# A change to a kernel

A Trainium2 kernel in raw Bass. Each change is traced through the code before it is run; then its result is given, and at the end why.

## The inputs

From the reference program:

~~~python
D_MODEL = 2048
BATCH = 1
SEQ = 256
DEPTH = 1
DEC_BATCH = 8
DEC_SEQ = 8
PAST_LEN = 2048
PAGE_SIZE = 128
MIX_WIDTH = D_MODEL
POOL_WIDTH = MIX_WIDTH // 2
POOL_WINDOWS = (2, 4, 8, 16)
POOL_GROUP = POOL_WIDTH // len(POOL_WINDOWS)
POOL_BUF = max(POOL_WINDOWS) - 1
RWKV_WIDTH = MIX_WIDTH - POOL_WIDTH
HEAD_DIM = 64
N_HEADS = RWKV_WIDTH // HEAD_DIM
DECAY_LORA = 64
AAA_LORA = 64
GATE_LORA = 160
SHIFT_WIDTH = 3 * RWKV_WIDTH + DECAY_LORA + AAA_LORA + GATE_LORA
PROJ_WIDTH = POOL_WIDTH + SHIFT_WIDTH
LNX_EPS = 64e-5
RMS_EPS = 1e-6
N_EXPERTS = 16
N_EXPERT_GROUPS = 4
EXPERTS_PER_GROUP = N_EXPERTS // N_EXPERT_GROUPS
TOP_K = 2
GROUP_SCORE_K = 2
D_EXPERT = D_MODEL // 2
MOE_BLOCK = 128
kernel_name = "hybrid_pool_rwkv7_moe_adaln_step"
~~~

The reference program's inputs, by name, type and shape:

~~~text
x_prompt: float32 [1, 256, 2048]
x_sample: float32 [8, 8, 2048]
state_wkv: float32 [1, 8, 16, 64, 64]
state_pool: float32 [1, 8, 15, 1024]
state_shift: float32 [1, 8, 3360]
c_prompt: float32 [1, 2048]
c_sample: float32 [8, 2048]
w_ada: float32 [1, 2048, 12288]
b_ada: float32 [1, 12288]
norm1_g: float32 [1, 2048]
norm2_g: float32 [1, 2048]
w_in: float32 [1, 2048, 4384]
w_pool: float32 [1, 4, 256, 256]
pool_scale: float32 [1, 1024]
mu_shift: float32 [1, 3360]
w0: float32 [1, 1024]
w2: float32 [1, 64, 1024]
a0: float32 [1, 1024]
a2: float32 [1, 64, 1024]
g2: float32 [1, 160, 1024]
k_k: float32 [1, 1024]
k_a: float32 [1, 1024]
r_k: float32 [1, 1024]
lnx_w: float32 [1, 1024]
lnx_b: float32 [1, 1024]
w_out: float32 [1, 2048, 2048]
w_router: float32 [2048, 16]
b_router: float32 [16]
w_gate: float32 [1, 16, 2048, 1024]
w_up: float32 [1, 16, 2048, 1024]
w_down: float32 [1, 16, 1024, 2048]
final_g: float32 [2048]
~~~

## The kernel

This version passes the check below. Parts that the changes do not touch are left out, as marked.

~~~python
from contextlib import ExitStack
import concourse.bass as bass
from concourse import mybir
from concourse.alu_op_type import AluOpType as ALU
ACT = mybir.ActivationFunctionType
AX = mybir.AxisListType
F32 = mybir.dt.float32
I32 = mybir.dt.int32
U32 = mybir.dt.uint32
P = 128
D = 2048
KT = D // P
NP_TOK, NB, NL = 256, 8, 8
T = NP_TOK + NB * NL
TILES = [(0, 128), (128, 128), (256, 64)]
NC9 = 1 + NB
# ... lines 17 to 19 left out
RW = 1024
HD = 64
PAIRS = RW // P
SH = 3 * RW + 64 + 64 + 160
PROJ = PW + SH
C = 64
NCH = T // C
EXT = BUF + NP_TOK
EXTS = BUF + NL
ZS = 1 + NL
ZW = 1 + NP_TOK + NB * ZS
# ... lines 31 to 37 left out
DECAY = 0.6065306597126334
K_MU, K_W0, K_A0, K_KK, K_KA, K_RK, K_LW, K_LB = 0, 3, 4, 5, 6, 7, 8, 9
# ... lines 40 to 42 left out
SH_A, SC_A, GT_A, SH_M, SC_M, GT_M = (k * KT for k in range(6))
def at(first, n=1):
    return slice(first, first + n) if isinstance(first, int) else bass.ds(first, n)
def earlier(eng, sem, turns, each=1):
    if not isinstance(turns, int) or turns > 0:
        eng.wait_ge(sem, turns * each)
class Order:
    def __init__(self, eng, sem, base=0):
        self.eng, self.sem, self.base, self.n = eng, sem, base, 0
    def did(self, ins):
        self.n += 1
        ins.then_inc(self.sem, 1)
        return ins
    def settle(self):
        self.eng.wait_ge(self.sem, self.base + self.n)
# ... lines 58 to 70 left out
def build(nc, A, O):
    ctx = ExitStack()
    with ctx:
# ... lines 74 to 80 left out
        PS = ctx.enter_context(nc.psum_tensor("PS", [P, 8, 512], F32))
        ident = sb("ident", [P, P])
        eps = sb("eps", [P, 2])
        PT = sb("PT", [P, P])
# ... lines 85 to 88 left out
        ring = sb("ring", [P, 6 * UNIT])
# ... lines 90 to 103 stand in the diff
        prep = ExitStack()
# ... lines 105 to 110 left out
        past_pe, past_ve, past_pool = (sem(n) for n in "past_pe past_ve past_pool".split())
# ... lines 112 to 119 left out
def phase_a(nc, A, O, sb, sem, sc, G):
    PS, ident, eps, PT, bT, adaT, silT = (G[k] for k in "PS ident eps PT bT adaT silT".split())
    hT, wbuf, abuf, sprevT, spT, onesb, onesd, asum = (G[k] for k in "hT wbuf abuf sprevT spT onesb onesd asum".split())
# ... lines 123 to 133 left out
        gs = G["gs"]
# ... lines 135 to 215 left out
            def turn(i):
                pe.wait_ge(ada_copied, i + 1)
                ada_turn(nc, PS[:, 3, :], asum, ident).then_inc(ada_mm, 1)
# ... lines 219 to 265 left out
            def ada_store(i):
                ve.wait_ge(ada_mm, i + 1)
                nc.vector.tensor_reduce(asum4[:, :, :], ada_parts(PS[:, 3, :]), AX.X, ALU.add).then_inc(ada_red, 1)
                ve.wait_ge(ada_red, i + 1)
                nc.vector.tensor_tensor(adaT[:, at(i * 4, 4), :], asum4[:, :, :],
                                        bT[:, at(i * 4, 4)].unsqueeze(2).broadcast_to([P, 4, NC9]),
                                        ALU.add).then_inc(ada_psum_free, 1)
# ... lines 273 to 321 left out
def modulate(nc, ve, o, hT, gs, sh, here=None, done=None):
    for k0 in range(0, KT, 4):
# ... lines 324 to 332 left out
        if done is not None:
            ve.sem_inc(done, 1)
def ext_prompt(e, k0=0, n=NP_TOK):
# ... lines 336 to 343 stand in the diff
    PS, ident, eps, PT, bT, adaT, silT, catT = (G[k] for k in "PS ident eps PT bT adaT silT catT".split())
    hT, wbuf, abuf, sprevT, spT, onesb, onesd, asum = (
        G[k] for k in "hT wbuf abuf sprevT spT onesb onesd asum".split())
    w_in, w_ada, ld_w = G["w_in"], G["w_ada"], G["ld_w"]
    past_pe, past_ve, past_pool = G["past_pe"], G["past_ve"], G["past_pool"]
    shift_out = G["shift_out"]
    W = [PS[:, 4 + b, :] for b in range(4)]
    with ExitStack() as es:
# ... lines 352 to 354 left out
        EW = EXT + NB * EXTS
        sraw, s0t, sfin, sout = (t(n, [P, NB, C]) for n in "sraw s0t sfin sout".split())
        ext, sa, sb_ = (x_[:, :, :].rearrange("p b i -> p (b i)")[:, 0:EW] for x_ in (sout, s0t, sfin))
# ... lines 358 to 361 left out
        late = t("late", [P, 2048])
# ... lines 363 to 373 stand in the diff
        lz, lzd = t("lz", [P, ZW]), bv
        w2a2, g2a, g2b = t("w2a2", [P, 2, P]), t("g2a", [P, P]), t("g2b", [P, P])
        pc, pomk = t("pc", [P, 10]), t("pomk", [P, 1])
# ... lines 377 to 382 stand in the diff
        ptok = bk[:, :, :, :].rearrange("p c x t -> p (c x t)")[:, 0:512]
# ... lines 384 to 392 stand in the diff
         ld_lora, ld_sraw, ld_a2) = s(
            "k_iota k_masks k_zero pre_mm pre_ev w_used pool_in pooled_ok t_pool2 t_pt ptok_ok ld_wp "
# ... lines 395 to 407 stand in the diff
        shrow = abuf[0:NC9].rearrange("p u k n -> p (u k n)")
# ... lines 409 to 415 left out
        UBASE = [len(range(j, NPRE, 3)) for j in range(3)]
        span = lambda b, n: PS[:, 4 + b:4 + b + (n + 511) // 512, :].rearrange("p b n -> p (b n)")[:, 0:n]
        half = [slice(C * h, C * h + C) for h in range(2)]
        cut = lambda x_: x_.rearrange("p (c t) -> p c t", t=C)
        def mix_out(act, g):
            act.wait_ge(t_pool, g + 1)
            for m_ in range(2):
                m = nc.scalar.activation(catT[:, 2 * g + m_, :], W[m_][:, 0:T], ACT.Copy,
                                         scale=PT[:, R_PS + 2 * g + m_:R_PS + 2 * g + m_ + 1])
            m.then_inc(mix_ev, 1)
        def masks(ve, o):
            ve.wait_ge(k_iota, 6)
            tt, ts = nc.vector.tensor_tensor, nc.vector.tensor_scalar
# ... lines 429 to 437 left out
            for n in range(6):
                o.settle()
                o.did(ts(mf[:, 0:C], mx[:, 0:C], float(2 ** n), None, ALU.is_ge))
                o.did(ts(mg[:, 0:C], mx[:, 0:C], float(2 ** (n + 1)), None, ALU.is_lt))
# ... lines 442 to 449 stand in the diff
                o.did(tt(lvl_n[:, n, :], mf[:, 0:C], mg[:, 0:C], ALU.mult))
# ... lines 451 to 458 left out
        def _(sp):
# ... lines 460 to 486 left out
            for dst, r0, nr in (("shift_p", 0, 1), ("shift_s", 1, NB)):
                sp.dma_start(O[dst][0], shrow[r0:r0 + nr, 0:SH]).then_inc(shift_out, 16)
        @block.gpsimd
        def _(pool):
# ... lines 491 to 494 left out
            for h in range(2):
# ... lines 496 to 507 stand in the diff
                nc.gpsimd.memset(rc[:, g, w - 1:], 1.0 / w)
# ... lines 509 to 513 left out
            nc.gpsimd.dma_start(g2b[0:32, :], A["g2"][0, P:160, 0:P]).then_inc(ld_lora, 16)
            nc.gpsimd.dma_start(g2a[:, :], A["g2"][0, 0:P, 0:P]).then_inc(ld_lora, 16)
            nc.gpsimd.dma_start(w2a2[0:64, 0, :], A["w2"][0, :, 0:P]).then_inc(ld_lora, 16)
            nc.gpsimd.dma_start(w2a2[64:P, 1, :], A["a2"][0, :, 0:P]).then_inc(ld_lora, 16)
            nc.gpsimd.dma_start(sraw[:, :, :], state_in[0:P]).then_inc(ld_sraw, 16)
            for hf in range(2):
                pool.wait_ge(ptok_ev, hf + 1)
                pool.dma_start(O["pool_p"][0, 0, :, 512 * hf:512 * hf + 512], ptok[C - BUF:C, :]).then_inc(out_p, 16)
                pool.dma_start(O["pool_s"][0, :, BUF - NL:BUF, 512 * hf:512 * hf + 512], ptok[C:P, :]).then_inc(out_p, 16)
# ... lines 523 to 529 stand in the diff
                o.did(nc.gpsimd.tensor_copy(inv[:, :, :], irep))
                for h, r in enumerate(half):
                    o.settle()
                    pool.sem_inc(past_pool, 1)
                    o.did(nc.gpsimd.tensor_copy(invt[r, :, h, :], irep[r]))
# ... lines 535 to 556 stand in the diff
                    nc.gpsimd.dma_start(g2b[0:32, :], A["g2"][0, P:160, at(n * P, P)]).then_inc(ld_lora, 16)
                    nc.gpsimd.dma_start(g2a[:, :], A["g2"][0, 0:P, at(n * P, P)]).then_inc(ld_lora, 16)
                    nc.gpsimd.dma_start(w2a2[0:64, 0, :], A["w2"][0, :, at(n * P, P)]).then_inc(ld_lora, 16)
                    nc.gpsimd.dma_start(w2a2[64:P, 1, :], A["a2"][0, :, at(n * P, P)]).then_inc(ld_lora, 16)
                    pool.wait_ge(t_s0, i + 1)
                    nc.gpsimd.dma_start(sraw[:, :, :], state_in[at(n * P, P)]).then_inc(ld_sraw, 16)
# ... lines 563 to 583 left out
            pool.wait_ge(out_w, 16 * 5 * PAIRS)
            pool.wait_ge(out_p, 16 * 5)
        @block.tensor
        def _(pe):
            def project(j, k, i):
# ... lines 589 to 595 stand in the diff
                if k == 0:
                    pe.wait_ge(G["s_wo"][j], 16)
                    pe.wait_ge(z_done, i + 1)
                elif k == KT - 2:
                    pe.wait_ge(fin, i)
# ... lines 601 to 639 left out
            def ada(i, ch, u):
                pe.wait_ge(ld_a2[u], 16 * (2 * i + ch + 1))
                if u == 0:
                    earlier(pe, a_red, 2 * i + ch)
                ada_half(nc, PS[:, 3, :], silT, abuf, u).then_inc(a_half, 1)
            def turn(i, ch):
                pe.wait_ge(a_cp, 2 * i + ch + 1)
                ada_turn(nc, PS[:, 3, :], asum, ident).then_inc(a_turn, 1)
            def pair(i, last):
                units = iter([(j, k) for j in (1, 0, 2) for k in range(KT - 1)] if last else
                             [(j, k) for j in (1, 0, 2) for k in range(KT)])
                def fill(n):
                    for _, (j, k) in zip(range(n), units):
                        if last:
                            mixed(j, k, i)
                        else:
                            project(j, k, i)
# ... lines 657 to 664 left out
                nc.tensor.matmul(W[2][:, 0:T], w2a2[:, 1, :], lwa[:, :], start=True, stop=True).then_inc(l_a, 1)
                earlier(pe, ln_ev, i, 2)
                nc.tensor.matmul(W[3][:, 0:T], g2a[:, :], lg1[:, :], start=True, stop=False)
                nc.tensor.matmul(W[3][:, 0:T], g2b[:, :], lg2[:, :], start=False, stop=True).then_inc(l_g, 1)
                ada(i, 0, 0)
                pe.wait_ge(sq_ok, i + 1)
                pe.wait_ge(s0_ev, i + 1)
# ... lines 672 to 697 stand in the diff
                m.then_inc(t_mm, 1)
                def each(bank, left, right, start, stop):
                    for c in range(NCH):
                        for h, r in enumerate(half):
                            m = nc.tensor.matmul(W[bank][r, c * C:(c + 1) * C], left(c, h), right(c, h),
                                                 start=(start and c == 0), stop=(stop and c == NCH - 1),
# ... lines 704 to 737 stand in the diff
                                             s0t[:, b, :], ra[:, 4, h, :, 8 * b:8 * b + 8],
# ... lines 739 to 742 left out
                for h, r in enumerate(half):
                    m = nc.tensor.matmul(W[2][r, 4 * C:5 * C], sgy[:, 1, :], ident[:, r], start=False, stop=False,
                                         skip_group_check=True)
                m.then_inc(t_g, 1)
# ... lines 747 to 753 stand in the diff
                    if c:
# ... lines 755 to 764 left out
                    for x_ in now:
                        for h, r in enumerate(half):
# ... lines 767 to 772 stand in the diff
                    for h, r in enumerate(half):
                        m = nc.tensor.matmul(W[1][r, 0:C], bkt[:, c, r], uv[:, c, r], start=True, stop=True,
                                             skip_group_check=True)
                    m.then_inc(t_st, 1)
                    for x_ in now:
                        for h, r in enumerate(half):
                            m = nc.tensor.matmul(W[3][r, x_ * C:(x_ + 1) * C], uv[:, x_, r], mm[:, x_, h, 0, :],
                                                 start=False, stop=(c == 3), skip_group_check=True)
# ... lines 781 to 793 stand in the diff
                nc.tensor.transpose(W[2][0:C, 0:P], st[:, :], ident[:, :])
# ... lines 795 to 806 stand in the diff
            pair(PAIRS - 1, True)
# ... lines 808 to 814 stand in the diff
                    m.then_inc(t_sh, 1)
# ... lines 816 to 820 left out
        def _(act):
# ... lines 822 to 839 left out
            nc.scalar.copy(ptok[:, :], W[2]).then_inc(ptok_ev, 1)
# ... lines 841 to 843 left out
            act.wait_ge(lzs_ok, 3)
# ... lines 845 to 850 stand in the diff
                    nc.scalar.copy(z3[:, j, 1 + NP_TOK:ZW].rearrange("p (b l) -> p b l", l=ZS)[:, :, 1:ZS],
                                   PS[:, j, NP_TOK:T].rearrange("p (b l) -> p b l", l=NL)).then_inc(z_ev, 1)
                act.wait_ge(t_s0, i + 1)
# ... lines 854 to 858 left out
                m.then_inc(s0_ev, 1)
                act.wait_ge(pc_ok, i + 1)
                act.wait_ge(l_q, i + 1)
                nc.scalar.activation(sg[:, :], W[1][:, 0:T], ACT.Sigmoid, bias=pc[:, K_W0:K_W0 + 1]).then_inc(lev, 1)
# ... lines 863 to 868 stand in the diff
                nc.scalar.activation(rn[:, :], rn[:, :], ACT.Exp, scale=-0.5).then_inc(ss_ev, 1)
# ... lines 870 to 887 stand in the diff
                        earlier(act, a_turn, i, 2)
                    else:
                        act.wait_ge(a_turn, 2 * i + 1)
# ... lines 891 to 899 stand in the diff
                    now = slice(0, 5, 4) if c == 0 else slice(c, c + 1)
                    act.wait_ge(t_g, 4 * i + c + 1)
# ... lines 902 to 917 stand in the diff
            pair(PAIRS - 1, True)
            act.wait_ge(t_sh, 1)
            nc.scalar.copy(shrow[:, 0:16 * P], PS[0:NC9, 3:7, :].rearrange("p b n -> p (b n)")).then_inc(sh_ev, 1)
# ... lines 921 to 924 left out
        def _(ve):
# ... lines 926 to 929 left out
            for q in range(8):
# ... lines 931 to 933 left out
                for n in range(g + 1):
                    dst, lo, d = (sa, sb_)[n % 2], 2 ** (n + 1) - 1, 2 ** n
# ... lines 936 to 951 left out
            for r, (q, n, dst) in enumerate(((8, P, lwa), (9, P, lg1), (10, 32, lg2))):
# ... lines 953 to 966 left out
                                                     op0=ALU.mult, op1=ALU.add))
# ... lines 968 to 981 stand in the diff
                    zc = z3[:, js, 1 + NP_TOK:ZW].rearrange("p j (b l) -> p j b l", l=ZS)
                    o.did(nc.vector.tensor_tensor(zd[:, js, NP_TOK:T].rearrange("p j (b l) -> p j b l", l=NL),
                                                  zc[:, :, :, 0:NL], zc[:, :, :, 1:ZS], ALU.subtract))
                    o.settle()
# ... lines 986 to 992 stand in the diff
                differ(slice(1, 2))
                shifted(1, zk[:, :])
                o.settle()
# ... lines 996 to 1033 stand in the diff
                    m = nc.vector.scalar_tensor_tensor(out=ra[r_, :, h, 1, :], in0=cut(kk[r_, :]), scalar=-1.0,
                                                       in1=cut(lame[r_, :]), op0=ALU.mult, op1=ALU.mult)
# ... lines 1036 to 1044 stand in the diff
                    return nc.vector.copy_predicated(dst, nc_, src)
                ve.wait_ge(t_mm, i + 1)
# ... lines 1047 to 1050 left out
                ve.sem_inc(abd_ok, 1)
                ve.wait_ge(rst, i + 1)
# ... lines 1053 to 1086 stand in the diff
                    nc.vector.tensor_copy(uv[0:C, now, 0:C], cut(W[0][:, 0:T])[0:C, now, :]).then_inc(u_ev, 1)
                    ve.wait_ge(t_st, 4 * i + c + 1)
# ... lines 1089 to 1094 left out
                    if c < 3:
                        ve.wait_ge(st_ok, 4 * i + c + 1)
# ... lines 1097 to 1115 stand in the diff
                o.did(nc.vector.tensor_tensor(yw[:, :], yw[:, :], cse[:, :], ALU.mult))
                o.settle()
                o.did(nc.vector.tensor_scalar(yw[:, :], yw[:, :], PT[:, at(8 * K_LW + i)], PT[:, at(8 * K_LB + i)],
                                              ALU.mult, ALU.add))
                o.settle()
                o.did(nc.vector.tensor_tensor(yw[:, :], yw[:, :], bv[:, :], ALU.add))
                o.settle()
                nc.vector.tensor_tensor(catT[:, at(i + 8), :], yw[:, :].unsqueeze(1), gg[:, :].unsqueeze(1), ALU.mult
                                        ).then_inc(fin, 1)
            def ada_store(i, ch, o, last):
                ve.wait_ge(a_turn, 2 * i + ch + 1)
                o.did(nc.vector.tensor_reduce(a4[:, :, :], ada_parts(PS[:, 3, :]), AX.X, ALU.add))
                o.settle()
                ve.sem_inc(a_red, 1)
                rows = at(32 + 4 * (2 * i + ch), 4)
                o.did(nc.vector.tensor_tensor(adaT[:, rows, :], a4[:, :, :],
                                              bT[:, rows].unsqueeze(2).broadcast_to([P, 4, NC9]), ALU.add))
            pair(0, False)
# ... lines 1134 to 1140 stand in the diff
    x2 = sb("x2", [P, 3, D])
# ... lines 1142 to 1161 left out
     x_ok, p2, w_own, sq_ok, f_own, fin_own) = (
# ... lines 1163 to 1177 left out
    mg = mt("mg", [P, KT, T])
# ... lines 1179 to 1667 left out
            def turned(b):
                ve.wait_ge(t_xt, b + 1)
                for q in range(2):
                    m = nc.vector.tensor_copy(xt[:, 8 * q:8 * q + 8, :].rearrange("p (h m) s -> p m h s", h=2),
                                              PS[:, 6 + q, :].rearrange("p (m h s) -> p m h s", m=4, h=2))
                m.then_inc(xt_ev, 1)
# ... lines 1674 to 1765 left out
def kernel(**inputs):
# ... lines 1767 to 1772 left out
    O = {n: nc.dram_tensor(f"out_{n}", shape, F32, kind="ExternalOutput").ap() for n, shape in OUTPUTS}
# ... lines 1774 to 1776 left out
~~~

## The check

Each version is built for the chip and then run in the instruction-level simulator with its race detector on. The run must end, and the outputs must be finite and agree with the reference within bounds. A version can fail by a data race, a semaphore race, a deadlock, NaN or inf, wrong values, a read of memory that it has not written, or a refusal by the build. The simulator fills memory that was never written with NaN and refuses most reads of bytes that still belong to an earlier tile.

## Change 1, to the kernel above

~~~diff
--- before.py
+++ after.py
@@ -90,14 +90,14 @@
         cut, taken = {}, 0
         for name, shape in (("hT", (KT, T)), ("abuf", (2, KT // 2, 512)), ("sprevT", (27, NB)), ("spT", (8, NB * BUF)),
                             ("asum", (512,)), ("onesb", (P,)), ("onesd", (P,)), ("gs", (KT, NC9)),
-                            ("zs", (NCH, C)), ("gs_", (NCH, C)), ("sgy", (2, C)), ("a4", (4, NC9))):
+                            ("mask_a", (NCH, C)), ("gs_", (NCH, C)), ("sgy", (2, C)), ("a4", (4, NC9))):
             size = 1
             for n in shape:
                 size *= n
             v, taken = ring[:, taken:taken + size], taken + size
             cut[name] = (v if len(shape) == 1 else v.rearrange("p (a b) -> p a b", a=shape[0]) if len(shape) == 2 else
                          v.rearrange("p (a b c) -> p a b c", a=shape[0], b=shape[1]))
-        hT, abuf, sprevT, spT, asum, onesb, onesd, gs, zs, gs_, sgy, a4 = cut.values()
+        hT, abuf, sprevT, spT, asum, onesb, onesd, gs, mask_a, gs_, sgy, a4 = cut.values()
         assert taken <= 4 * UNIT
         wo = ring[:, 4 * UNIT:6 * UNIT].rearrange("p (j k n) -> p j k n", j=4, k=KT)
         wbuf = wo[:, 0:3]
@@ -336,8 +336,8 @@
     return e[:, BUF + k0:BUF + k0 + n]
 def ext_sample(e, k0=BUF, n=NL):
     return e[:, EXT:EXT + NB * EXTS].rearrange("p (b l) -> p b l", l=EXTS)[:, :, k0:k0 + n]
-F_PREP, F_TOK, F_MM, F_LEVEL, F_G, F_U, F_ST, F_SCAN, F_END = 11, 3, 3, 1, 1, 1, 1, 4, 2
-N_DVE, N_POOL = 41, 10
+F_PREP, F_VT, F_TOK, F_Z, F_E, F_G, F_U, F_ST, F_Y, F_SCAN, F_END = 8, 2, 3, 2, 1, 1, 1, 1, 1, 4, 2
+N_DVE, N_POOL = 42, 8
 NPRE = 11
 LEVELS = 5
 def phase_b(nc, A, O, sb, sem, sc, G):
@@ -363,11 +363,10 @@
         wp = late[:, :].rearrange("p (g k n) -> p g k n", g=4, k=2)
         kk, rn, ka, k2, rk, bv, tb, yw = (t(n, [P, T]) for n in "kk rn ka k2 rk bv tb yw".split())
         plast = t("plast", [P, P])
-        mrow, mcol = t("mrow", [P, P], I32), t("mcol", [P, P], I32)
-        mx, mf, mg = t("mx", [P, P], I32), kk[:, 0:P], rn[:, 0:P]
+        mf, mg = kk[:, 0:P], rn[:, 0:P]
         mask_p, mask_s = t("mask_p", [P, P]), t("mask_s", [P, P])
-        lvl_t, lvl_n = t("lvl_t", [P, C], I32), t("lvl_n", [P, 6, C], I32)
-        mask_a, ident2 = t("mask_a", [P, NCH, C]), t("ident2", [P, C])
+        lvl_t, lvl_n = t("lvl_t", [P, 6, C], I32), t("lvl_n", [P, 6, C], I32)
+        ident2 = t("ident2", [P, C])
         bmask, bmask_i = t("bmask", [P, NB]), t("bmask_i", [P, NB], I32)
         rmask = t("rmask", [P, T])
         lwa, lg1, lg2 = t("lwa", [P, T]), t("lg1", [P, T]), t("lg2", [P, T])
@@ -377,6 +376,8 @@
         z3 = t("z3", [P, 3, ZW])
         zr, zk, vp = t("zr", [P, T]), t("zk", [P, T]), t("vp", [P, C + T])
         sg, aa, gg, cs, cse = (t(n, [P, T]) for n in "sg aa gg cs cse".split())
+        cx = ka
+        mrow, mcol, mx = (v[:, 0:P].bitcast(I32) for v in (cs, gg, sg))
         lam, ilam, lame = (t(n, [P, T]) for n in "lam ilam lame".split())
         ra = t("ra", [P, NCH, 2, 2, C])
         bk = t("bk", [P, NCH, 2, C])
@@ -384,9 +385,9 @@
         bkt = late[:, 1280:1920].rearrange("p (c j) -> p c j", c=NCH)
         uv = t("uv", [P, NCH, P])
         mm = late[:, 0:1280].rearrange("p (c h x t) -> p c h x t", c=NCH, h=2, x=2)
-        abd, invt = (t(n, [P, NCH, 2, C]) for n in "abd invt".split())
+        abd, invt, zbd = (t(n, [P, NCH, 2, C]) for n in "abd invt zbd".split())
         inv = t("inv", [P, NCH, C])
-        zs, gs_, sgy, a4 = (G[n] for n in "zs gs_ sgy a4".split())
+        mask_a, gs_, sgy, a4 = (G[n] for n in "mask_a gs_ sgy a4".split())
         st, stl, pout = late[:, 1920:1984], late[:, 1984:2048], t("pout", [C, P])
         zlast = t("zlast", [P, 27, NC9])
         (k_iota, k_masks, k_zero, pre_mm, pre_ev, w_used, pool_in, pooled_ok, t_pool, t_pt, ptok_ok, ld_wp,
@@ -395,13 +396,13 @@
             "ld_lora ld_sraw ld_a2")
         ld_a2 = [ld_a2, sem("ld_a3", sc)]
         wu, h_ok, n_own, ln_ev, ssm_ok = s("wu0 wu1 wu2"), *s("h_ok n_own ln_ev ssm_ok")
-        (t_s0, s0_ev, l_q, l_a, l_g, lev, z_ev, z_done, pc_ok, t_ss, sq_ok, ss_ev, t_bs, rk_ok, bs_ev, bk_ok, bk2_ok,
-         ra_ok, t_tok, tok_ev, t_mm, mm_ev, mm2_ev, abd_ok, rst, t_z, z_cp, t_e, t_t, inv_ok, bd_ok, a_half,
+        (t_s0, s0_ev, l_q, l_a, l_g, lev, z_ev, z_done, pc_ok, t_ss, sq_ok, ss_ev, t_bs, rk_ok, bs_ev, bk_ok,
+         t_vt, vt_ev, t_et, mm0_ev, zl_ok, ra_ok, t_tok, tok_ev, t_mm, mm_ev, mm2_ev, abd_ok, rst, t_z, z_cp, t_e, inv_ok, bd_ok, a_half,
          a_cp, a_turn, a_red, t_sg, sg_ev, t_g, g_ev, t_u, u_ev, u_ev2, t_st, st_ok, t_y, uvx_ok, t_sf, sf_ok, t_so,
          so_ev, yt_ev, t_mn, yc_ok, t_vr, vr_ev, fin, cs_ok, cse_ok, e_ok, k2_ok, out_w, a_own, v_own, p_own, t_sh,
          sh_ev, out_p, mix_ev, ptok_ev, ext_ok, ext_used, lzs_ok, lora_ok) = s(
-            "t_s0 s0_ev l_q l_a l_g lev z_ev z_done pc_ok t_ss sq_ok ss_ev t_bs rk_ok bs_ev bk_ok bk2_ok "
-            "ra_ok t_tok tok_ev t_mm mm_ev mm2_ev abd_ok rst t_z z_cp t_e t_t inv_ok bd_ok a_half "
+            "t_s0 s0_ev l_q l_a l_g lev z_ev z_done pc_ok t_ss sq_ok ss_ev t_bs rk_ok bs_ev bk_ok "
+            "t_vt vt_ev t_et mm0_ev zl_ok ra_ok t_tok tok_ev t_mm mm_ev mm2_ev abd_ok rst t_z z_cp t_e inv_ok bd_ok a_half "
             "a_cp a_turn a_red t_sg sg_ev t_g g_ev t_u u_ev u_ev2 t_st st_ok t_y uvx_ok t_sf sf_ok t_so "
             "so_ev yt_ev t_mn yc_ok t_vr vr_ev fin cs_ok cse_ok e_ok k2_ok out_w a_own v_own p_own t_sh "
             "sh_ev out_p mix_ev ptok_ev ext_ok ext_used lzs_ok lora_ok")
@@ -442,8 +443,8 @@
                 o.settle()
                 o.did(tt(mf[:, 0:C], mf[:, 0:C], mg[:, 0:C], ALU.mult))
                 o.settle()
+                o.did(tt(lvl_t[:, n, :], mf[:, 0:C], mask_p[:, C:P], ALU.mult))
                 if n == 0:
-                    o.did(tt(lvl_t[:, :], mf[:, 0:C], mask_p[:, C:P], ALU.mult))
                     o.did(nc.vector.tensor_copy(mask_a[:, 4, :], mask_s[:, C:P]))
                 o.did(ts(mg[:, 0:C], mask_p[:, 0:C], -1.0, 1.0, ALU.mult, ALU.add))
                 o.settle()
@@ -496,12 +497,12 @@
                 nc.gpsimd.iota(bmask_i[64 * h:64 * h + 64, :], pattern=[[-8, NB]], base=0,
                                channel_multiplier=1).then_inc(k_iota, 1)
             pool.wait_ge(k_iota, 6)
-            for x_ in (ext, rmask, ra, abd, invt, uv, vp, z3, lz, g2b, lg2, w2a2, zlast):
+            for x_ in (ext, rmask, ra, abd, invt, zbd, uv, vp, z3, lz, g2b, lg2, w2a2, zlast):
                 nc.gpsimd.memset(x_ if x_ is ext else x_[:], 1.0 if x_ is rmask else 0.0).then_inc(p_own, 1)
-            pool.wait_ge(p_own, 13)
+            pool.wait_ge(p_own, 14)
             for r in half:
                 nc.gpsimd.tensor_copy(ident2[r, :], ident[r, r]).then_inc(p_own, 1)
-                pool.wait_ge(p_own, 14 + (r is half[1]))
+                pool.wait_ge(p_own, 15 + (r is half[1]))
             nc.gpsimd.memset(rmask[:, 0:NP_TOK:C], 0.0)
             nc.gpsimd.memset(rmask[:, NP_TOK:T:NL], 0.0)
             for g, w in enumerate(WIN):
@@ -523,7 +524,7 @@
                 pool.wait_ge(out_p, 16 * (3 + 2 * hf))
                 pool.sem_inc(ptok_ok, 1)
             def pair(i, last):
-                o = Order(pool, p_own, 15 + i * N_POOL)
+                o = Order(pool, p_own, 16 + i * N_POOL)
                 earlier(pool, t_y, i)
                 pool.sem_inc(past_pool, 1)
                 irep = ident2[:, :].unsqueeze(1).broadcast_to([P, NCH, C])
@@ -535,22 +536,15 @@
                     o.did(nc.gpsimd.memset(uv[r, :, r], 0.0))
                 o.settle()
                 pool.sem_inc(rst, 1)
-                pool.wait_ge(cs_ok, i + 1)
-                earlier(pool, fin, i)
-                nc.gpsimd.tensor_tensor(cse[:, :], cs[:, :], sg[:, :], ALU.subtract).then_inc(cse_ok, 1)
                 pool.wait_ge(lev, 3 * i + 2)
                 pool.sem_inc(past_pool, 1)
                 o.did(nc.gpsimd.tensor_scalar(ka[:, :], aa[:, :], pc[:, K_KA:K_KA + 1], pomk[:, 0:1], ALU.mult, ALU.add))
                 o.settle()
-                pool.wait_ge(z_done, i + 1)
+                pool.wait_ge(sq_ok, i + 1)
                 nc.gpsimd.tensor_tensor(k2[:, :], zk[:, :], ka[:, :], ALU.mult).then_inc(k2_ok, 1)
                 pool.wait_ge(k2_ok, i + 1)
-                pool.wait_ge(e_ok, 3 * i + 1)
-                earlier(pool, t_sf, i)
-                for h, r in enumerate(half):
-                    o.did(nc.gpsimd.tensor_tensor(bk[r, :, 1 - h, :], cut(k2[r, :]), cut(ilam[r, :]), ALU.mult))
-                    o.settle()
-                pool.sem_inc(bk2_ok, 1)
+                pool.wait_ge(cs_ok, i + 1)
+                nc.gpsimd.tensor_tensor(cx[:, :], cs[:, :], sg[:, :], ALU.subtract).then_inc(cse_ok, 1)
                 if not last:
                     n = i + 1
                     pool.wait_ge(l_g, i + 1)
@@ -589,7 +583,9 @@
                 if k == 0:
                     pe.wait_ge(ld_w[j], WBASE[j] + 16 * (i + 2))
                     pe.wait_ge(z_done, i + 1)
-                m = nc.tensor.matmul(PS[:, j, 0:T], wbuf[:, j, k, :], hT[:, k, :], start=(k == 0), stop=(k == KT - 1))
+                for r in half:
+                    m = nc.tensor.matmul(PS[r, j, 0:T], wbuf[:, j, k, r], hT[:, k, :], start=(k == 0),
+                                         stop=(k == KT - 1), skip_group_check=True)
                 if k == KT - 1:
                     m.then_inc(wu[j], 1)
             def mixed(j, k, i):
@@ -672,26 +668,25 @@
                 nc.tensor.matmul(W[0][:, 0:T], onesb[:, :], tb[:, :], start=True, stop=True).then_inc(t_ss, 1)
                 ada(i, 0, 1)
                 fill(F_PREP)
-                pe.wait_ge(rk_ok, i + 1)
-                pe.wait_ge(lev, 3 * i + 1)
-                nc.tensor.matmul(W[1][:, 0:T], onesb[:, :], rk[:, :], start=True, stop=True).then_inc(t_bs, 1)
                 pe.wait_ge(z_done, i + 1)
-                pe.wait_ge(ssm_ok, i + 1)
                 pe.wait_ge(lev, 3 * i + 3)
                 for c in range(NCH):
-                    dst = W[0][:, c * P:(c + 1) * P] if c < 4 else W[3][:, P:2 * P]
-                    nc.tensor.transpose(dst, vp[:, c * C:c * C + P], ident[:, :])
+                    dst = W[1][:, c * P:(c + 1) * P] if c < 4 else W[3][:, P:2 * P]
+                    m = nc.tensor.transpose(dst, vp[:, c * C:c * C + P], ident[:, :])
+                m.then_inc(t_vt, 1)
+                fill(F_VT)
+                pe.wait_ge(vt_ev, i + 1)
                 pe.wait_ge(bk_ok, i + 1)
-                pe.wait_ge(bk2_ok, i + 1)
                 for c in range(NCH):
                     dst = W[2][:, c * P:(c + 1) * P] if c < 4 else W[3][:, 0:P]
                     m = nc.tensor.transpose(dst, bk[:, c].rearrange("p x t -> p (x t)"), ident[:, :])
                 m.then_inc(t_tok, 1)
                 fill(F_TOK)
-                pe.wait_ge(tok_ev, i + 1)
+                pe.wait_ge(ssm_ok, i + 1)
                 pe.wait_ge(ra_ok, i + 1)
-                pe.wait_ge(bs_ev, i + 1)
                 for c in range(NCH):
+                    if c == 4:
+                        pe.wait_ge(tok_ev, i + 1)
                     m = nc.tensor.matmul(W[c // 2][:, (c % 2) * 256:(c % 2) * 256 + 256],
                                          bk[:, c].rearrange("p x t -> p (x t)"),
                                          ra[:, c].rearrange("p h x t -> p (h x t)"), start=True, stop=True)
@@ -704,34 +699,27 @@
                                                  skip_group_check=True)
                     return m
                 each(3, lambda c, h: ra[:, c, h, 1, :], lambda c, h: bk[:, c, h, :], True, True).then_inc(t_z, 1)
-                fill(F_MM)
-                def turned():
-                    pe.sem_inc(past_pe, 1)
-                    for c in range(NCH):
-                        m = nc.tensor.transpose(W[c // 4][0:C, (c % 4) * P:(c % 4 + 1) * P], inv[:, c, :], ident[:, :])
-                    m.then_inc(t_t, 1)
+                ada(i, 1, 0)
                 for n in range(1, LEVELS + 1):
-                    pe.wait_ge(inv_ok, 6 * i + n)
+                    pe.wait_ge(inv_ok, 5 * i + n)
                     if n == 1:
                         pe.wait_ge(abd_ok, i + 1)
+                    each(3, lambda c, h: abd[:, c, h, :], lambda c, h: inv[:, c, :], True, True).then_inc(t_z, 1)
+                    if n == 2:
+                        turn(i, 0)
                     else:
-                        pe.wait_ge(mm_ev, i + 1)
-                        turned()
-                    each(3, lambda c, h: abd[:, c, h, :], lambda c, h: inv[:, c, :], True, True).then_inc(t_z, 1)
-                    if n == 1:
-                        fill(F_LEVEL)
-                    elif n == 2:
-                        turn(i, 0)
-                    elif n <= 4:
-                        ada(i, 1, n - 3)
+                        fill(F_Z)
                     pe.wait_ge(z_cp, 5 * i + n)
                     pe.wait_ge(bd_ok, 6 * i + n)
                     if n == 1:
                         pe.wait_ge(mm2_ev, i + 1)
-                    each(2, lambda c, h: invt[:, c, h, :], lambda c, h: zs[:, c, :], True, True).then_inc(t_e, 1)
-                    fill(F_LEVEL)
-                pe.wait_ge(inv_ok, 6 * i + 6)
-                turned()
+                    if n < LEVELS:
+                        each(2, lambda c, h: invt[:, c, h, :], lambda c, h: zbd[:, c, h, :], True, True).then_inc(t_e, 1)
+                    if n == 1:
+                        pe.wait_ge(mm0_ev, i + 1)
+                    each(0, lambda c, h: zbd[:, c, h, :], lambda c, h: invt[:, c, h, :], True, True).then_inc(t_et, 1)
+                    fill(F_E)
+                pe.wait_ge(mm_ev, i + 1)
                 for b in range(NB):
                     for h, r in enumerate(half):
                         m = nc.tensor.matmul(W[3][r, 0:P].rearrange("p (x t) -> p x t", x=2)[:, :, 8 * b:8 * b + 8],
@@ -747,7 +735,7 @@
                 for h, r in enumerate(half):
                     nc.tensor.matmul(W[3][r, 4 * C:5 * C], ident[:, r], sgy[:, 0, :], start=True, stop=False,
                                      skip_group_check=True)
-                turn(i, 1)
+                ada(i, 1, 1)
                 pe.wait_ge(bd_ok, 6 * i + 6)
                 for c in range(4):
                     now = (0, 4) if c == 0 else (c,)
@@ -767,6 +755,9 @@
                             m = nc.tensor.matmul(W[0][r, x_ * C:(x_ + 1) * C], invt[:, x_, h, :], gs_[:, x_, :],
                                                  start=(c == 0 and x_ == 0), stop=(c == 3), skip_group_check=True)
                     m.then_inc(t_u, 1)
+                    if c == 3:
+                        pe.wait_ge(rk_ok, i + 1)
+                        nc.tensor.matmul(W[2][:, 0:T], onesb[:, :], rk[:, :], start=True, stop=True).then_inc(t_bs, 1)
                     fill(F_U)
                     pe.wait_ge(u_ev, 4 * i + c + 1)
                     pe.wait_ge(u_ev2, 4 * i + c + 1)
@@ -781,13 +772,21 @@
                     if c < 3:
                         fill(F_ST)
                 m.then_inc(t_y, 1)
+                fill(F_Y)
+                turn(i, 1)
                 pe.wait_ge(uvx_ok, i + 1)
                 pe.sem_inc(past_pe, 1)
                 for h, r in enumerate(half):
                     m = nc.tensor.matmul(W[0][r, :], bkt[:, 4, r], uvx[:, h].rearrange("p b i -> p (b i)"),
                                          start=True, stop=True, skip_group_check=True)
                 m.then_inc(t_sf, 1)
+                pe.wait_ge(yt_ev, i + 1)
+                nc.tensor.matmul(W[3][:, 0:T], onesd[:, :], yw[:, :], start=True, stop=True).then_inc(t_mn, 1)
                 fill(F_SCAN)
+                pe.wait_ge(yc_ok, i + 1)
+                nc.tensor.matmul(W[3][:, 0:T], onesd[:, :], tb[:, :], start=True, stop=True).then_inc(t_vr, 1)
+                fill(F_END)
+                pe.wait_ge(bs_ev, i + 1)
                 pe.wait_ge(st_ok, 4 * i + 4)
                 pe.wait_ge(sf_ok, i + 1)
                 pe.sem_inc(past_pe, 1)
@@ -795,12 +794,7 @@
                 for q in range(4):
                     m = nc.tensor.transpose(W[1][:, q * P:(q + 1) * P], sfin[:, 2 * q:2 * q + 2, :], ident[:, :])
                 m.then_inc(t_so, 1)
-                fill(F_END)
-                pe.wait_ge(yt_ev, i + 1)
-                nc.tensor.matmul(W[0][:, 0:T], onesd[:, :], yw[:, :], start=True, stop=True).then_inc(t_mn, 1)
                 fill(KT * 3)
-                pe.wait_ge(yc_ok, i + 1)
-                nc.tensor.matmul(W[3][:, 0:T], onesd[:, :], tb[:, :], start=True, stop=True).then_inc(t_vr, 1)
             pair(0, False)
             with pe.Fori(1, PAIRS - 1) as i:
                 pair(i, False)
@@ -808,7 +802,7 @@
             pe.wait_ge(yc_ok, PAIRS)
             pe.wait_ge(so_ev, 2 * PAIRS)
             pe.wait_ge(a_red, 2 * PAIRS)
-            pe.wait_ge(z_done, PAIRS)
+            pe.wait_ge(zl_ok, PAIRS)
             for j in range(27):
                 n, r = min(P, SH - j * P), j % 16
                 if j == 16:
@@ -845,6 +839,7 @@
             nc.scalar.activation(lg1[:, :], lg1[:, :], ACT.Sigmoid)
             nc.scalar.activation(lg2[0:32, :], lg2[0:32, :], ACT.Sigmoid).then_inc(lora_ok, 1)
             def pair(i, last):
+                earlier(act, zl_ok, i)
                 for j in (1, 0, 2):
                     act.wait_ge(wu[j], UBASE[j] + 1 + i)
                     nc.scalar.copy(z3[:, j, 1:1 + NP_TOK], PS[:, j, 0:NP_TOK])
@@ -863,6 +858,9 @@
                 act.wait_ge(l_a, i + 1)
                 nc.scalar.activation(aa[:, :], W[2][:, 0:T], ACT.Sigmoid, bias=pc[:, K_A0:K_A0 + 1]).then_inc(lev, 1)
                 nc.scalar.preload_act_table_set("natural_log_exp_and_others")
+                act.wait_ge(l_g, i + 1)
+                earlier(act, fin, i)
+                nc.scalar.copy(gg[:, :], W[3][:, 0:T]).then_inc(lev, 1)
                 act.wait_ge(ssm_ok, i + 1)
                 nc.scalar.activation(rn[:, :], rn[:, :], ACT.Ln).then_inc(ln_ev, 1)
                 act.wait_ge(ln_ev, 2 * i + 1)
@@ -870,18 +868,16 @@
                 act.wait_ge(cs_ok, i + 1)
                 nc.scalar.activation(ilam[:, :], cs[:, :], ACT.Exp, scale=DECAY).then_inc(e_ok, 1)
                 nc.scalar.activation(lam[:, :], cs[:, :], ACT.Exp, scale=-DECAY).then_inc(e_ok, 1)
-                act.wait_ge(l_g, i + 1)
-                earlier(act, fin, i)
-                nc.scalar.copy(gg[:, :], W[3][:, 0:T]).then_inc(lev, 1)
                 act.wait_ge(cse_ok, i + 1)
-                nc.scalar.activation(lame[:, :], cse[:, :], ACT.Exp, scale=-DECAY).then_inc(e_ok, 1)
-                act.wait_ge(t_tok, i + 1)
-                nc.scalar.copy(bkt[:, :, :].rearrange("p c j -> p (c j)"), span(2, 5 * P))
+                nc.scalar.activation(lame[:, :], cx[:, :], ACT.Exp, scale=-DECAY).then_inc(e_ok, 1)
+                act.wait_ge(t_vt, i + 1)
                 for h, r in enumerate(half):
                     v = half[1 - h]
-                    nc.scalar.copy(uv[v, 0:4, r], W[0].rearrange("p (c j) -> p c j", j=P)[v, :, r])
+                    nc.scalar.copy(uv[v, 0:4, r], W[1].rearrange("p (c j) -> p c j", j=P)[v, :, r])
                     m = nc.scalar.copy(uv[v, 4, r], W[3][v, P + C * h:P + C * h + C])
-                m.then_inc(tok_ev, 1)
+                m.then_inc(vt_ev, 1)
+                act.wait_ge(t_tok, i + 1)
+                nc.scalar.copy(bkt[:, :, :].rearrange("p c j -> p (c j)"), span(2, 5 * P)).then_inc(tok_ev, 1)
                 def a_copy(ch):
                     act.wait_ge(a_half, 4 * i + 2 * ch + 2)
                     if ch == 0:
@@ -891,9 +887,11 @@
                     nc.scalar.copy(asum[:, :], PS[:, 3, :]).then_inc(a_cp, 1)
                 for n in range(1, LEVELS + 1):
                     act.wait_ge(t_z, 6 * i + n + 1)
-                    nc.scalar.copy(zs[:, :, :].rearrange("p c t -> p (c t)"), W[3][:, 0:T]).then_inc(z_cp, 1)
-                    if n in (1, 4):
-                        a_copy(n // 4)
+                    for h, r in enumerate(half):
+                        m = nc.scalar.copy(zbd[r, :, h, :], cut(W[3][r, 0:T]))
+                    m.then_inc(z_cp, 1)
+                    if n == 1:
+                        a_copy(0)
                 act.wait_ge(t_sg, i + 1)
                 nc.scalar.copy(sgy[:, :, :].rearrange("p x t -> p (x t)"), W[3][:, 0:P]).then_inc(sg_ev, 1)
                 for c in range(4):
@@ -902,16 +900,20 @@
                     nc.scalar.copy(gs_[:, now, :], cut(W[2][:, 0:T])[:, now, :]).then_inc(g_ev, 1)
                     act.wait_ge(t_u, 4 * i + c + 1)
                     nc.scalar.copy(uv[half[1], now, half[1]], cut(W[0][:, 0:T])[half[1], now, :]).then_inc(u_ev2, 1)
+                    if c == 1:
+                        a_copy(1)
                 act.wait_ge(t_y, i + 1)
                 nc.scalar.copy(yw[:, :], W[3][:, 0:T]).then_inc(yt_ev, 1)
+                act.wait_ge(t_vr, i + 1)
+                nc.scalar.activation(cse[:, :], W[3][:, 0:T], ACT.Ln, bias=eps[:, 1:2]).then_inc(ln_ev, 1)
+                act.wait_ge(ln_ev, 2 * i + 2)
+                nc.scalar.activation(cse[:, :], cse[:, :], ACT.Exp, scale=-0.5).then_inc(vr_ev, 1)
                 act.wait_ge(t_so, i + 1)
                 earlier(act, out_w, i, 80)
                 nc.scalar.copy(pout[:, :], W[2][0:C, 0:P]).then_inc(so_ev, 1)
                 nc.scalar.copy(sout[:, :, :].rearrange("p b j -> p (b j)"), W[1]).then_inc(so_ev, 1)
-                act.wait_ge(t_vr, i + 1)
-                nc.scalar.activation(cse[:, :], W[3][:, 0:T], ACT.Ln, bias=eps[:, 1:2]).then_inc(ln_ev, 1)
-                act.wait_ge(ln_ev, 2 * i + 2)
-                nc.scalar.activation(cse[:, :], cse[:, :], ACT.Exp, scale=-0.5).then_inc(vr_ev, 1)
+                if not last:
+                    nc.scalar.preload_act_table_set("sigmoid_and_others")
             pair(0, False)
             with act.Fori(1, PAIRS - 1) as i:
                 pair(i, False)
@@ -968,14 +970,16 @@
                 o.settle()
                 ve.sem_inc(pre_ev, 1)
                 ve.sem_inc(lzs_ok, 1)
+            def first(i, o):
+                for j in range(3):
+                    zc = z3[:, j, 1 + NP_TOK:ZW].rearrange("p (b l) -> p b l", l=ZS)
+                    o.did(nc.vector.tensor_copy(zc[:, :, 0].unsqueeze(1), sprevT[:, at(i + 8 * j), :]))
+            first(0, o)
+            o.settle()
             base = o.n
             def pair(i, last):
                 o = Order(ve, v_own, base + i * N_DVE)
                 o.did(nc.vector.tensor_copy(pc[:, :].unsqueeze(2), PT[:, 0:80].rearrange("p (k q) -> p k q", q=8)[:, :, at(i)]))
-                def first(j):
-                    ve.wait_ge(wu[j], UBASE[j] + 1 + i)
-                    zc = z3[:, j, 1 + NP_TOK:ZW].rearrange("p (b l) -> p b l", l=ZS)
-                    o.did(nc.vector.tensor_copy(zc[:, :, 0].unsqueeze(1), sprevT[:, at(i + 8 * j), :]))
                 def differ(js):
                     o.did(nc.vector.tensor_tensor(zd[:, js, 0:NP_TOK], z3[:, js, 0:NP_TOK], z3[:, js, 1:1 + NP_TOK],
                                                   ALU.subtract))
@@ -986,7 +990,6 @@
                 def shifted(j, dst, r=slice(0, P)):
                     o.did(nc.vector.scalar_tensor_tensor(out=dst, in0=zd[r, j, :], scalar=pc[r, K_MU + j:K_MU + j + 1],
                                                          in1=PS[r, j, 0:T], op0=ALU.mult, op1=ALU.add))
-                first(1)
                 o.settle()
                 nc.vector.tensor_scalar(pomk[:, :], pc[:, K_KA:K_KA + 1], -1.0, 1.0, ALU.mult, ALU.add).then_inc(pc_ok, 1)
                 ve.wait_ge(z_ev, 3 * i + 1)
@@ -996,38 +999,31 @@
                 o.did(nc.vector.tensor_scalar(kk[:, :], zk[:, :], pc[:, K_KK:K_KK + 1], None, ALU.mult))
                 o.settle()
                 nc.vector.tensor_tensor(tb[:, :], kk[:, :], kk[:, :], ALU.mult).then_inc(sq_ok, 1)
-                first(0)
-                first(2)
                 ve.wait_ge(z_ev, 3 * i + 3)
-                o.settle()
                 differ(slice(0, 3, 2))
                 shifted(0, zr[:, :])
                 shifted(2, vp[0:C, C:C + T], half[0])
                 shifted(2, vp[C:P, 0:T], half[1])
-                for j in range(3):
-                    o.did(nc.vector.tensor_copy(zlast[:, at(i + 8 * j), :], z3[:, j, NP_TOK:ZW:ZS].unsqueeze(1)))
                 o.settle()
                 ve.sem_inc(z_done, 1)
+                ve.wait_ge(t_ss, i + 1)
+                nc.vector.tensor_scalar(rn[:, :], W[0][:, 0:T], 1e-24, None, ALU.max).then_inc(ssm_ok, 1)
                 ve.wait_ge(lev, 3 * i + 1)
                 nc.vector.tensor_tensor_scan(cs[:, :], rmask[:, :], sg[:, :], 0.0, ALU.mult, ALU.add).then_inc(cs_ok, 1)
-                ve.wait_ge(t_ss, i + 1)
-                nc.vector.tensor_scalar(rn[:, :], W[0][:, 0:T], 1e-24, None, ALU.max).then_inc(ssm_ok, 1)
-                if not isinstance(i, int) or i:
-                    norm(i - 1)
-                ve.wait_ge(k2_ok, i + 1)
-                nc.vector.scalar_tensor_tensor(out=rk[:, :], in0=zr[:, :], scalar=pc[:, K_RK:K_RK + 1], in1=k2[:, :],
-                                               op0=ALU.mult, op1=ALU.mult).then_inc(rk_ok, 1)
                 ve.wait_ge(ss_ev, i + 1)
                 o.did(nc.vector.tensor_tensor(kk[:, :], kk[:, :], rn[:, :], ALU.mult))
                 o.settle()
                 o.did(nc.vector.tensor_tensor(tb[:, :], kk[:, :], aa[:, :], ALU.mult))
                 o.settle()
-                ve.wait_ge(e_ok, 3 * i + 3)
+                ve.wait_ge(k2_ok, i + 1)
+                ve.wait_ge(e_ok, 3 * i + 1)
                 for h, r in enumerate(half):
+                    o.did(nc.vector.tensor_tensor(bk[r, :, 1 - h, :], cut(k2[r, :]), cut(ilam[r, :]), ALU.mult))
                     m = nc.vector.tensor_tensor(bk[r, :, h, :], cut(tb[r, :]), cut(ilam[r, :]), ALU.mult)
                     if h == 0:
                         o.did(m)
                 m.then_inc(bk_ok, 1)
+                ve.wait_ge(e_ok, 3 * i + 3)
                 for h in range(2):
                     r_ = slice(C * h, C * h + C)
                     o.did(nc.vector.tensor_tensor(ra[r_, :, h, 0, :], cut(zr[r_, :]), cut(lam[r_, :]), ALU.mult))
@@ -1036,9 +1032,6 @@
                     if h == 0:
                         o.did(m)
                 m.then_inc(ra_ok, 1)
-                ve.wait_ge(t_bs, i + 1)
-                o.did(nc.vector.tensor_tensor(bv[0:C, :], W[1][0:C, 0:T], vp[0:C, C:C + T], ALU.mult))
-                nc.vector.tensor_tensor(bv[C:P, :], W[1][C:P, 0:T], vp[C:P, 0:T], ALU.mult).then_inc(bs_ev, 1)
                 def put(dst, mask, src):
                     ve.sem_inc(past_ve, 1)
                     nc_ = mask.unsqueeze(1).broadcast_to([mask.shape[0], NCH, C])
@@ -1053,34 +1046,40 @@
                 ve.wait_ge(t_z, 6 * i + 1)
                 put(inv[:, :, :], lvl_n[:, 0, :], cut(W[3][:, 0:T])).then_inc(inv_ok, 1)
                 for h, r in enumerate(half):
-                    m = put(invt[r, :, h, :], lvl_t[r, :], abd[r, :, h, :])
+                    m = put(invt[r, :, h, :], lvl_t[r, 0, :], abd[r, :, h, :])
                     if h == 0:
                         o.did(m)
                 m.then_inc(bd_ok, 1)
-                def spread(n):
-                    ve.wait_ge(t_t, 5 * i + n)
-                    for h, r in enumerate(half):
-                        m = nc.vector.tensor_copy(invt[r, :, h, :],
-                                                  span(0, 5 * P).rearrange("p (c j) -> p c j", j=P)[0:C, :, r])
-                        if h == 0:
-                            o.did(m)
-                    m.then_inc(bd_ok, 1)
                 def masked(b, mask, n):
                     return nc.vector.tensor_tensor(
                         mm[:, 2 * b:2 * b + n].rearrange("p c h x t -> p (c h) (x t)"),
                         W[b][:, 0:256 * n].rearrange("p (g n) -> p g n", n=P),
                         mask[:, :].unsqueeze(1).broadcast_to([P, 2 * n, P]), ALU.mult)
                 masked(2, mask_s, 1).then_inc(mm2_ev, 1)
-                o.did(masked(0, mask_p, 2))
-                masked(1, mask_p, 2).then_inc(mm_ev, 1)
+                masked(0, mask_p, 2).then_inc(mm0_ev, 1)
                 for n in range(1, LEVELS + 1):
-                    if n >= 2:
-                        spread(n - 1)
-                    ve.wait_ge(t_e, 5 * i + n)
-                    put(inv[:, :, :], lvl_n[:, n, :], cut(W[2][:, 0:T])).then_inc(inv_ok, 1)
-                    if n == 2:
+                    if n < LEVELS:
+                        ve.wait_ge(t_e, 4 * i + n)
+                        put(inv[:, :, :], lvl_n[:, n, :], cut(W[2][:, 0:T])).then_inc(inv_ok, 1)
+                    ve.wait_ge(t_et, 5 * i + n)
+                    for h, r in enumerate(half):
+                        m = put(invt[r, :, h, :], lvl_t[r, n, :], cut(W[0][r, 0:T]))
+                        if h == 0:
+                            o.did(m)
+                    m.then_inc(bd_ok, 1)
+                    if n == 1:
+                        masked(1, mask_p, 2).then_inc(mm_ev, 1)
+                    elif n == 2:
                         ada_store(i, 0, o, last)
-                spread(5)
+                    elif n == 3:
+                        for j in range(3):
+                            o.did(nc.vector.tensor_copy(zlast[:, at(i + 8 * j), :], z3[:, j, NP_TOK:ZW:ZS].unsqueeze(1)))
+                        o.settle()
+                        ve.sem_inc(zl_ok, 1)
+                        if not last:
+                            first(i + 1, o)
+                nc.vector.scalar_tensor_tensor(out=rk[:, :], in0=zr[:, :], scalar=pc[:, K_RK:K_RK + 1], in1=k2[:, :],
+                                               op0=ALU.mult, op1=ALU.mult).then_inc(rk_ok, 1)
                 for c in range(4):
                     now = slice(0, 5, 4) if c == 0 else slice(c, c + 1)
                     ve.wait_ge(t_u, 4 * i + c + 1)
@@ -1097,19 +1096,22 @@
                         o.did(nc.vector.tensor_scalar(stl[:, :], st[:, :], lam[:, C * c + 2 * C - 1:C * c + 2 * C],
                                                       None, ALU.mult))
                         o.settle()
+                ve.wait_ge(t_bs, i + 1)
+                o.did(nc.vector.tensor_tensor(bv[0:C, :], W[2][0:C, 0:T], vp[0:C, C:C + T], ALU.mult))
+                nc.vector.tensor_tensor(bv[C:P, :], W[2][C:P, 0:T], vp[C:P, 0:T], ALU.mult).then_inc(bs_ev, 1)
                 ada_store(i, 1, o, last)
                 ve.wait_ge(t_sf, i + 1)
                 earlier(ve, so_ev, i, 2)
                 o.did(nc.vector.tensor_tensor(sfin[:, :, :], W[0].rearrange("p (b j) -> p b j", j=C), s0t[:, :, :], ALU.add))
-                o.settle()
+                ve.wait_ge(t_mn, i + 1)
+                o.did(nc.vector.tensor_tensor(yw[:, :], yw[:, :], W[3][:, 0:T], ALU.subtract))
+                o.settle()
+                nc.vector.tensor_tensor(tb[:, :], yw[:, :], yw[:, :], ALU.mult).then_inc(yc_ok, 1)
                 nc.vector.tensor_tensor(sfin[:, :, :], sfin[:, :, :],
                                         lam[:, NP_TOK + NL - 1:T:NL].unsqueeze(2).broadcast_to([P, NB, C]), ALU.mult
                                         ).then_inc(sf_ok, 1)
-                ve.wait_ge(t_mn, i + 1)
-                o.did(nc.vector.tensor_tensor(yw[:, :], yw[:, :], W[0][:, 0:T], ALU.subtract))
-                o.settle()
-                nc.vector.tensor_tensor(tb[:, :], yw[:, :], yw[:, :], ALU.mult).then_inc(yc_ok, 1)
-                assert o.n == N_DVE, o.n
+                norm(i)
+                assert o.n == N_DVE - (3 if last else 0), o.n
             def norm(i):
                 o = Order(ve, n_own, 3 * i)
                 ve.wait_ge(vr_ev, i + 1)
@@ -1134,7 +1136,6 @@
             with ve.Fori(1, PAIRS - 1) as i:
                 pair(i, False)
             pair(PAIRS - 1, True)
-            norm(PAIRS - 1)
 def phase_mix(nc, A, O, sb, sem, G):
     PS, ident, eps, PT, adaT, catT, ring, wo, w_out, s_wo, past_pe, past_pool, ld_w = (
         G[k] for k in "PS ident eps PT adaT catT ring wo w_out s_wo past_pe past_pool ld_w".split())
~~~

### Trace

Step 1. The hunks in order.
- Ring carve: the slot `zs` (NCH, C) becomes `mask_a`, same shape.
- Constants: new `F_*` fill counts, `N_DVE` 41 to 42, `N_POOL` 10 to 8.
- Buffers: `mrow`, `mcol`, `mx` alias `cs`, `gg`, `sg`; `lvl_t` gets six levels; `cx = ka`; `zbd` is new.
- Semaphores: `bk2_ok` and `t_t` go; `t_vt`, `vt_ev`, `t_et`, `mm0_ev`, `zl_ok` come.
- Masks: `lvl_t[:, n, :]` is written for every n.
- Pool: 14 memsets, bases 15/16; `bk` products leave Pool; `cx` replaces `cse`.
- PE: `project` is split in halves; `v` transposes go to W[1]; the level loop uses `zbd` and `t_et`; `ada`, `turn`, `t_bs`, `t_mn`, `t_vr` move.
- ACT: `gg` copy earlier, `vt_ev`, `zbd` copies, `a_copy(1)` at c == 1, the `vr` pair earlier.
- DVE: `first` moves to the previous pair, `bk` products arrive, the transposed inverse is put from W[0], `norm(i)` closes the pair.

Step 2. Ring and aliases. Is `mask_a` written while its ring bytes serve something else? The carve gives it its own interval, formerly used by `zs`. How G is filled is left out. `mx` lies on `sg`: ACT writes `sg` after `act.wait_ge(pc_ok, i + 1)`, and `pc_ok` comes from DVE's `pair`. The call of `masks` is not printed. Space: 1536 and 1280 bytes leave per partition, 1280 (`lvl_t`) and 2560 (`zbd`) arrive, so growth is 1024; no total can be formed.

Step 3. Does the builder assertion hold? New DVE `did` counts: `pc` 1, `differ` twice 2 = 4, `shifted` 4, `kk` 1, `kk*rn` 1, `tb` 1, `bk` 3, `ra` 3, first `invt` 1, levels 5, `ada_store` 4, `zlast` 3, `first` 3, `stl` 3, `bv` 1, `sfin` 1, `yw` 1: 40. The old printed ones sum to 39 against 41, so the left-out lines hold 2, giving 42. The last pair skips `first`, 39, as `N_DVE - (3 if last else 0)` says. Pool loses exactly its two `bk` products: 10 - 2 = 8. Memsets 14 plus two copies are 16, the new base.

Step 4. Projection halves: `PS[r, j, 0:T]` from `wbuf[:, j, k, r]`. Does the second start clear the first half's bits? The Trainium skill's PSUM page limits `first_mm` to the quadrants that the matmul writes, and the halves use different ones. The last half carries `wu[j]`; the TensorE page says matmuls complete in program order.

Step 5. Bank reuse ahead of the levels. W[1] transposes wait `lev` 3i+3, which follows the ACT read of `sg`'s source; W[3]'s `gg` copy is that third count. `vt_ev` precedes the W[2]/W[3] transposes. The `t_mm` matmuls write W[0] and W[1] at c = 0..3 after `ssm_ok` and `vt_ev`; c = 4 writes W[2] after `tok_ev`. Closed by `if c == 4: pe.wait_ge(tok_ev, i + 1)`.

Step 6. Level counts. `inv_ok` rises once plus four times per pair: 5i+n matches. `t_e` is four per pair and DVE waits 4i+n. `t_et` is five, `bd_ok` six, `z_cp` five. `invt` is rewritten only after `t_et`. The transposed product `zbd.T @ invt` is the transpose of `invt.T @ zbd`, so `lvl_t[r, n, :]` is the right mask.

Step 7. The moved `ada` on PE. In pair order the calls are now: `ada(i, 0, 0)`, `ada(i, 0, 1)` (before `fill(F_PREP)`), then right after the first `t_z`:
`ada(i, 1, 0)`
and only inside the loop, `if n == 2: turn(i, 0)`. What does `ada(i, 1, 0)` wait for? With u == 0 it runs `earlier(pe, a_red, 2 * i + ch)`. For i = 0, ch = 1 this is turns = 1, an int above zero, so PE waits `a_red >= 1`.

Step 8. Who raises `a_red`? The printed increment is DVE's `ada_store`: `ve.sem_inc(a_red, 1)`, after `ve.wait_ge(a_turn, 2*i + ch + 1)`. The first is `ada_store(i, 0, o, last)` at DVE's n == 2; for i = 0 it needs `a_turn >= 1`. `a_turn` is raised by PE's `turn`, whose first call, `turn(0, 0)`, stands in PE's own stream behind the blocked wait. The final `pe.wait_ge(a_red, 2 * PAIRS)` agrees with two increments per pair, hence none before this point.

Step 9. Could DVE arrive at that increment another way? DVE finishes `put(inv...)`, the first `invt` and the first two `masked` products, then at n = 1 waits `t_e >= 1`, which PE also has not issued. ACT waits `t_z >= 2`. Pool goes on only as far as its waits allow. Even if DVE reached n == 2, `a_turn` would be 0. The previous order placed `ada(i, 1, n - 3)` at n = 3, after `turn(i, 0)` at n = 2; the wait could then be met. The change moved the call across the turn that feeds it. PE is one in-order sequencer for waits: the reorder window in the TensorE page pulls only LDWEIGHTS ahead, never `turn`'s matmul past a semaphore wait.

Step 10. Remaining places, briefly. `turn(i, 1)` follows `a_copy(1)` at c == 1, needing `a_half` 4i+4 from `ada(i, 1, 1)`, issued before the scan: consistent. `zl_ok` i is waited by ACT before `z3` is overwritten, and `first(i + 1)` writes columns NP_TOK+1+9b, which ACT's copies skip. `cx` overwrites `ka` only after `k2_ok`. `norm(i)` waits `vr_ev`, fed by `t_vr`, which PE issues before its `bs_ev` wait; no cycle there.

Step 11. Weighing. The circular wait in steps 7 and 8 is met in pair 0, on every schedule, with no data dependence: PE waits `a_red >= 1`, DVE needs `a_turn >= 1`, PE issues that only later. No earlier certain fault shows, and the assertion sums close. The forecast is a deadlock in the first pair.

Verdict before the run: it deadlocks (chance of passing: 3 in 100).

### Result

The version deadlocked.

~~~text
DeadlockException: Deadlock detected!
simulate(): machine quiescent with 49 timeline(s) still parked — deadlock:
  core 0 I-1257: parked on SemWait { wait: SyncWait { sync_type: semaphore, id: 204, ant_name: Some("a_red"), wait_mode: sem_ge_imm, wait_value: Some(1), wait_reg: None }, receive_overhead_ns: 29 }
  core 0 I-2743: parked on SemWait { wait: SyncWait { sync_type: semaphore, id: 196, ant_name: Some("t_z"), wait_mode: sem_ge_imm, wait_value: Some(2), wait_reg: None }, receive_overhead_ns: 8 }
[cut]
~~~

## Trying a fix

Steps 7 to 9 found this: the parked `a_red` wait for 1 is that of `ada(0, 1, 0)`, and `t_z` at 2 is the consequence on ACT. The call must follow `turn(i, 0)`; n == 3 restores that order, and `ada(i, 1, 1)` already stands later.

~~~diff
--- before.py
+++ after.py
@@ -700,5 +700,4 @@
                     return m
                 each(3, lambda c, h: ra[:, c, h, 1, :], lambda c, h: bk[:, c, h, :], True, True).then_inc(t_z, 1)
-                ada(i, 1, 0)
                 for n in range(1, LEVELS + 1):
                     pe.wait_ge(inv_ok, 5 * i + n)
@@ -708,4 +707,6 @@
                     if n == 2:
                         turn(i, 0)
+                    elif n == 3:
+                        ada(i, 1, 0)
                     else:
                         fill(F_Z)
~~~

At n == 3 PE has issued `turn(i, 0)` and level 2's `t_et`, so DVE can reach `ada_store(i, 0, o, last)` without PE going further. One `fill(F_Z)` per pair goes, but the closing `fill(KT * 3)` takes up those units, and no semaphore total changes. The remaining risk is a fault later in the pair that the deadlock hid, above all among left-out lines; the printed counts and bank waits agree. Chance of passing: 77 in 100.

The patched version passed the check.

The pass confirms the order of events: with `ada(i, 1, 0)` behind `turn(i, 0)`, no pair blocks, though the patched version was not run on a chip. The patch cures the fault and gives up one part of the change, the call ahead of the levels; n == 3 is where it stood before. By the printed waits, a place directly before `ada(i, 1, 1)` would serve too, but it was not run, and the loads that raise `ld_a2` stand in left-out lines. The change's other hunks were not tested alone.

## Why change 1 failed

The deciding rule comes from the code: a wait cannot be met by an increment whose chain of causes is queued behind that wait in the same engine's stream. Before the change, `turn(i, 0)` at n == 2 preceded `ada(i, 1, n - 3)` at n == 3. A chip would hang as well (not run); the Trainium skill's page on debugging hangs names an unsatisfiable set of semaphore waits as a cause.

The trace in hindsight. Steps 7 and 8 decided it, and both hold. The recounts in steps 2 and 3 hold too: 40 printed DVE counts plus 2 inferred from left-out lines give 42, and space grows by 1024 bytes per partition.

The trace did not follow the `a_cp` arm: `turn(i, 0)` needs `a_copy(0)`, which ACT reaches only after the second `t_z` batch. Moving the turn alone ahead of the call would therefore still have blocked; moving the call back behind the turn leaves that arm as it was.

Step 2 left the call of `masks` open. The patched version keeps `N_DVE`, `mask_a` and the aliases, so this check found no fault in them.

To carry over. When a change moves a call that waits on a semaphore earlier in one engine's stream, follow that semaphore back through every engine to the increment that meets the wait, and check that no link of the chain is issued behind the moved wait in that same stream.
